# A change to a kernel

A Trainium2 kernel in raw Bass. Each change is traced through the code before it is run; then its result is given, and at the end why.

## The inputs

From the reference program:

~~~python
D_MODEL = 1024
BATCH = 1
SEQ = 256
DEPTH = 2
D_CONV = D_MODEL // 2
D_POOL = D_MODEL // 2
CONV_K = 31
POOL_WINDOWS = (2, 4, 8, 16)
N_POOL_GROUPS = len(POOL_WINDOWS)
POOL_GROUP = D_POOL // N_POOL_GROUPS
POOL_OUT_GROUP = D_MODEL // N_POOL_GROUPS
N_BRANCHES = 2
D_IN = 2 * D_CONV + D_POOL + N_BRANCHES * D_MODEL
N_EXPERT_GROUPS = 4
EXPERTS_PER_GROUP = 8
N_EXPERTS = N_EXPERT_GROUPS * EXPERTS_PER_GROUP
TOP_K = 2
D_EXPERT = D_MODEL // 4
N_MOD = 6
EPS = 1e-6
HEAD_DIM = 64
N_HEADS = D_MODEL // HEAD_DIM
SWA_Q_HEADS = N_HEADS // 2
SWA_KV_HEADS = max(1, SWA_Q_HEADS // 4)
MOBA_HEADS = N_HEADS - SWA_Q_HEADS
SWA_WIDTH = SWA_Q_HEADS * HEAD_DIM
SWA_KV_WIDTH = SWA_KV_HEADS * HEAD_DIM
MOBA_WIDTH = MOBA_HEADS * HEAD_DIM
MIX_WIDTH = SWA_WIDTH + MOBA_WIDTH
IN_COLS = SWA_WIDTH + 2 * SWA_KV_WIDTH + 3 * MOBA_WIDTH
SWA_WINDOW = 128
SWA_BLOCK = 128
MOBA_BLOCK = 256
MOBA_TOPK = 3
MOBA_Q_CHUNK = 128
T5_BUCKETS = 32
T5_MAX_DIST = 128
N_MOD_2 = 9
def setup_inputs(seed=0):
    out = dict(first_inputs(seed))
    for name, value in second_inputs(seed + 1).items():
        if name != "x":
            out[name + "_2"] = value
    return out
def setup_inputs(seed=0):
    import zlib
    import numpy as np
    out = dict(_drawn_inputs(seed))
    spreads = {}
    factors = {'conv_b': 4.547,
     'conv_ln_g': 3.743,
     'conv_ln_b': 7.085,
     'b_conv_out': 5.677,
     'b_router_group': 27.118,
     'b_router_expert': 6.597,
     'mix_b_in_2': 5.396,
     'attn_sinks_2': 4.4,
     'group_gain_2': 7.184,
     'ada_b_2': 2.836}
    for name, (base, spread) in spreads.items():
        noise = np.random.default_rng([zlib.crc32(name.encode()), seed]).standard_normal(out[name].shape)
        drawn = base * np.exp(spread * noise) if base else spread * noise
        out[name] = __import__('jax').numpy.asarray(drawn.astype(out[name].dtype))
    for name, factor in factors.items():
        out[name] = (out[name] * factor).astype(out[name].dtype)
    return out
~~~

## The kernel

This version passes the check below. Parts that the changes do not touch are left out, as marked.

~~~python
import math
from contextlib import ExitStack
import numpy as np
import concourse.bass as bass
from concourse import mybir
F32 = mybir.dt.float32
F32R = mybir.dt.float32r
ALU = mybir.AluOpType
ACT = mybir.ActivationFunctionType
X = mybir.AxisListType.X
P = 128
T = 256
D = 1024
KD = D // P
TH = T // P
# ... lines 16 to 23 left out
GRP = 4
EPG = 8
NE = GRP * EPG
# ... lines 27 to 35 left out
RING = 4
BUF = 3 * KD * 256
COLS = 768
AC = COLS // P
ARENA = 10560
WINDOWS_MAX = T // P
SLOTS = GRP * P
# ... lines 43 to 46 left out
EXPERT_1 = [16 + e for e in range(28)] + [45, 46, 48, 50]
# ... lines 48 to 54 left out
AHEAD_2 = [29, 31, 32]
FFN_2B = [30] + [33 + e for e in range(10)]
UNITS_2 = 40
assert UNITS_1 % RING == 0 and UNITS_2 % RING == 0
# ... lines 59 to 65 stand in the diff
NR_1 = 92
ROWS_2 = dict(ada=(0, 72), pre=(72, 24), post=(96, 24))
NR_2 = 120
ROWS_3 = dict(q=(0, 4), k=(4, 1), qb=(5, 4), kb=(9, 4), gain=(13, 8))
NR_3 = 21
ROW_LOADS = 9
# ... lines 72 to 78 stand in the diff
def build(nc, a, out, scratch):
    with ExitStack() as ctx:
        def sb(name, shape):
# ... lines 82 to 93 stand in the diff
        acc = sb("acc", [P, 2, COLS])
        std = sb("std", [P, 2 * T])
        rstd = std
        ident = sb("ident", [P, P])
        ones = sb("ones", [P, P])
# ... lines 99 to 102 left out
        mod = sb("mod", [P, 72])
# ... lines 104 to 112 left out
        before = sb("before", [P, P])
# ... lines 114 to 116 left out
        cslot = sb("cslot", [P, WINDOWS_MAX, NE])
        stat = sb("stat", [P, 4, 8])
        ps = ctx.enter_context(nc.psum_tensor("ps", [P, 8, 512], F32))
        wsp = nc.alloc_sbuf_tensor_at("wsp", [P, SPLITS, 2, PIECE], F32R, offset=arena_at)
        at = arena_at + 4 * SPLITS * 2 * PIECE
# ... lines 122 to 131 left out
        ga, at = carve(0, KD, T)
        gb, at = carve(at, KD, T)
        vpad, at = carve(at, KC, PAD + T)
        cv, at = carve(at, KC, T)
        sg, at = carve(at, KC, T)
        upad, at = carve(at, KC, UPAD + T)
        w1, at = carve(at, KC, UPAD + T)
        w2, at = carve(at, KC, UPAD + T)
        assert at <= ARENA
        hg, at = carve(0, WINDOWS_MAX, KD * SLOTS)
        hg = hg.rearrange("p w (k s) -> p w k s", k=KD)
        gsel, _ = carve(at, WINDOWS_MAX, TH * SLOTS)
        gsel = gsel.rearrange("p w (h s) -> p w h s", h=TH)
        yg, at = carve(at, WINDOWS_MAX, D)
        gselT, at = carve(at, WINDOWS_MAX, GRP * T)
        gselT = gselT.rearrange("p w (g t) -> p w g t", g=GRP)
        actT, at = carve(at, 2, WINDOWS_MAX * 2 * P)
        actT = actT.rearrange("p s (w c n) -> p s w c n", w=WINDOWS_MAX, c=2)
        assert at <= ARENA + 2 * KD * T
        htok = tA.rearrange("p k t -> p (k t)").rearrange("p (h d) -> p h d", h=TH)
        hsg = nc.alloc_sbuf_tensor_at("hsg", [P, 2, KD, SLOTS], F32R, offset=arena_at)
# ... lines 153 to 162 stand in the diff
        qb, at = carve(at, 4, T)
        kb, at = carve(at, 4, T)
        vb, at = carve(at, TH, 2 * T)
        yT, at = carve(at, KD, T)
        sc, at = carve(at, 4, 384)
        pr, at = carve(at, 4, 384)
        pt, at = carve(at, 2, 384)
        assert at <= ARENA
        landed = [(sem(f"landed{i}"), sem(f"landed_low{i}")) for i in range(RING)]
        free = [(sem(f"free{i}"), sem(f"free_low{i}")) for i in range(RING)]
        small = [sem("small1"), sem("small2")]
        rows_in, rows_read = sem("rows_in"), sem("rows_read")
        first_in, consts, init_t, init_v, bias_w, bias_r, bias_m, out_s, out_e, fin = (
            sem(n) for n in "first_in consts init_t init_v bias_w bias_r bias_m out_s out_e fin".split())
        arrived, all_in, layer_go = sem("arrived"), sem("all_in"), sem("layer_go")
        cleared = [sem(n) for n in NAMES] + [sem(n) for n in ("act_own", "dve_own", "pool_own", "pe_own")]
        S = Named(**{n: s for n, s in zip(NAMES, cleared)})
# ... lines 180 to 194 left out
        def wait_landed(eng, blk, l, unit, extra=0, parts=(0, 1)):
            for part in parts:
                eng.wait_ge(landed[unit % RING][part], (turn(blk, l, unit) + extra + 1) * (32, 16)[part])
        def release(eng, unit, parts=(0, 1)):
            for part in parts:
                eng.sem_inc(free[unit % RING][part], 1)
        def units_in(u):
            return u - 1 if u >= AHEAD else 1
        def boundary(eng, own, n, clears=False):
            eng.drain().then_inc(arrived, 1)
            if clears:
                eng.wait_ge(arrived, (n + 1) * 4)
                eng.sem_inc(all_in, 1)
                first, last = cleared[0].num, cleared[-1].num
                assert last - first == len(cleared) - 1
                eng.sem_clear(range(first, last + 1))
# ... lines 211 to 213 left out
        def w3(unit):
            return ring[:, unit % RING, :].rearrange("p (g k n) -> p g k n", g=3, k=KD)
        def wada(unit):
            return ring[:, unit % RING, :].rearrange("p (k n) -> p k n", k=KD)
        def wdown(unit):
            return ring[:, unit % RING, 2 * KD * 256:].rearrange("p (c n) -> p c n", c=2)
        def piece(unit, n):
# ... lines 221 to 226 stand in the diff
            return v.rearrange("p (g k n) -> p g k n", g=2, k=2) if n < 4 else v
        def row(v, blk_rows, name, i=0, n=1):
            at = blk_rows[name][0] + i
            return v[:, at:at + n]
        vA, vB = vec[:, 0, :], vec[:, 1, :]
        @block.sync
        def _(sp):
            def acquire(blk, l, unit, extra=0, parts=(0, 1)):
                for part in parts:
                    sp.wait_ge(free[unit % RING][part], turn(blk, l, unit) + extra + 1)
            def send(unit, i, dst, src):
                sp.dma_start(dst, src).then_inc(landed[unit % RING][i // 2], 16)
# ... lines 239 to 248 left out
            def ahead_unit(blk, l, u):
                unit = (AHEAD_1, AHEAD_2)[blk][u]
                cols = slice(u * COLS, (u + 1) * COLS)
# ... lines 252 to 256 left out
                with sp.Else():
# ... lines 258 to 260 left out
                    else:
                        sp.sem_inc(landed[unit % RING][0], 32)
                        sp.sem_inc(landed[unit % RING][1], 16)
            def group_unit(blk, l, unit, w, groups):
# ... lines 265 to 267 left out
                for g, col in enumerate(groups):
                    cols = slice(col * 256, (col + 1) * 256)
                    last = g == len(groups) - 1
                    parts = ((0, KD),) if not last or len(groups) == 3 else (
                        ((0, 4), (4, 8)) if len(groups) == 2 else THIRDS)
                    for k0, k1 in parts:
                        send(unit, i, w3(unit)[:, g, k0:k1, :], kpn(wl, cols, k0, k1))
# ... lines 275 to 286 stand in the diff
                    send(unit, g, w3(unit)[:, g], w[bass.ds(l, 1), f, :, bass.ds(e * 256, 256)].rearrange(
                        "a (k p) n -> p (a k) n", p=P))
                acquire(1, l, unit, extra, (1,))
                send(unit, 2, wdown(unit), a.ffn_w_down_2[bass.ds(l, 1), f, bass.ds(e * 256, 256), :].rearrange(
# ... lines 291 to 307 left out
            def rows_2(l):
                lc = bass.ds(l, 1)
                def put(dst, src):
                    sp.dma_start(dst, src).then_inc(rows_in, 16)
# ... lines 312 to 349 left out
            with sp.Fori(0, L) as l:
# ... lines 351 to 364 left out
                for half in range(2):
                    cols = slice(half * 512, half * 512 + 512)
# ... lines 367 to 424 left out
        def _(pe):
# ... lines 426 to 447 left out
            def vectors(n_a, n_b):
                pe.transpose(ps[:, 4, 0:n_a], stg[0:n_a, 0, :], ident[0:n_a, 0:n_a])
                pe.transpose(ps[:, 4, 128:128 + n_b], stg[0:n_b, 1, :], ident[0:n_b, 0:n_b]).then_inc(S.vec_t, 1)
                pe.wait_ge(S.vec_t, 1)
                pe.sem_inc(rows_read, 1)
            def thrice(dst, slot, n, w, v_hi, v_lo, start, stop):
                hi, lo = (w(split_part(slot, part, n)) for part in range(2))
# ... lines 455 to 457 left out
            def gate_up(at, count, ready=None):
                for q in range(4):
                    pe.wait_ge(S.wlo, count + q + 1)
                    for k in (2 * q, 2 * q + 1):
                        if ready is not None:
                            pe.wait_ge(S.hl, ready + k + 1)
# ... lines 464 to 469 left out
                    last.then_inc(S.wused, 1)
            def down(at, count, slot, first, final):
                for c in range(2):
                    pe.wait_ge(S.wlo, count + c + 1)
                    for d in range(KD):
                        last = thrice(ps[:, 4 + d // 2, d % 2 * T:(d % 2 + 1) * T], (at + c) % SPLITS, 4 + c,
                                      lambda w: w[:, d * P:(d + 1) * P],
                                      asp[:, slot, 0, c, :], asp[:, slot, 1, c, :],
                                      start=(first and c == 0 and d % 2 == 0), stop=(final and c == 1))
                    last.then_inc(S.wused, 1)
# ... lines 480 to 573 stand in the diff
            pe.wait_ge(consts, 4)
            pe.transpose(ps[:, 4, 0:24], stg[0:24, 0, :], ident[0:24, 0:24]).then_inc(init_t, 1)
            mm(ps[0:NH, 5, 0:384], rt[0:BUCKETS, 0:NH], rt[0:BUCKETS, 16:400], start=True, stop=True
               ).then_inc(init_t, 1)
# ... lines 578 to 586 left out
            for i in range(NH // 2):
                if i >= 4:
                    pe.wait_ge(bias_m, i - 3)
                mm(ps[:, 4 + i % 4, :], act[:].rearrange("p a b t -> p (a b t)")[:, 0:P],
                   ring[:, 3, i * 512:(i + 1) * 512], start=True, stop=True).then_inc(init_t, 1)
# ... lines 592 to 596 left out
            with pe.Fori(0, L) as l:
# ... lines 598 to 603 left out
                for i in range(14):
                    u, g = divmod(i, 3)
                    unit = WIN_1[u]
                    if g != 1:
                        wait_landed(pe, 0, l, unit, parts=(g // 2,))
                    if i == 13:
                        wait_landed(pe, 0, l, unit, parts=(1,))
# ... lines 611 to 700 left out
                mm(ps[:, 4, 2 * GRP:3 * GRP], ones[:], og[:, 1, :], start=False, stop=True).then_inc(S.rank, 1)
                def gather(nw):
                    for w in range(nw):
                        for g in range(GRP):
                            for hf in range(TH):
                                last = pe.transpose(ps[:, 6 + g // 2, g % 2 * T + hf * P:g % 2 * T + (hf + 1) * P],
                                                    gsel[:, w, hf, g * P:(g + 1) * P], ident[:])
                        last.then_inc(S.gt_t, 1)
                        for k in range(KD):
                            n = w * KD + k
# ... lines 711 to 717 stand in the diff
                    pe.wait_ge(S.cs_t, 1)
                    for w in range(nw):
                        for g in range(GRP):
                            for hf in range(TH):
                                at = w * NE + g * EPG
                                last = mm(ps[:, 4, at:at + EPG], gsel[:, w, hf, g * P:(g + 1) * P],
                                          rt[:, 184 + hf * EPG:184 + (hf + 1) * EPG], start=(hf == 0),
                                          stop=(hf == TH - 1))
                    last.then_inc(S.cs, 1)
                    pe.wait_ge(S.gathl if nw == 1 else S.gath, KD * nw)
# ... lines 728 to 742 left out
            with pe.Fori(0, L) as l:
# ... lines 744 to 746 left out
                for f in range(2):
# ... lines 748 to 751 left out
                    def dn(e, at, count, done, first=False, final=False):
                        pe.wait_ge(S.act, done)
                        down(at, count, (base + e) % 2, first, final)
                    if f:
                        pe.wait_ge(S.prod, base)
                    gate_up(0, pb, KD * f)
                    pe.wait_ge(S.prod, base + 1)
# ... lines 759 to 834 left out
                    for i in range(NH + 3):
# ... lines 836 to 851 left out
                        if t >= 0:
# ... lines 853 to 857 left out
                            bank = t // 2 % 2
# ... lines 859 to 883 left out
        def _(eng):
            own = Own(eng, act_own)
            act_ = nc.scalar.activation
            def squares(n, src, ready, first, each=1):
                for k in range(KD):
                    if ready is not None:
                        eng.wait_ge(ready, first + k * each)
                    act_(tA[:, k, :], src(k), ACT.Square).then_inc(S.sq, 1)
# ... lines 892 to 895 left out
            def shift(p, at, mods, split=False):
                eng.wait_ge(S.ada_mod, units_in(mods - 1))
                for k in range(KD):
                    eng.wait_ge(S.hn, KD * p + k + 1)
                    act_(hsp[:, 0, k, :] if split else h[:, k, :], h[:, k, :], ACT.Identity,
                         bias=mod[:, at + k:at + k + 1]).then_inc(S.h, 1)
            def xk(k):
                return x[:, k, :]
            def high(at, count, l, unit, n, extra=0):
                if n in (0, 4):
                    wait_landed(eng, 1, l, unit, extra, (n // 4,))
                if not isinstance(count, int) or count >= SPLITS:
                    eng.wait_ge(S.wused, count - SPLITS + 1)
                act_(split_part(at % SPLITS, 0, n), piece(unit, n), ACT.Identity).then_inc(S.whi, 1)
            def gate_silu(slot, count):
                eng.wait_ge(S.wused, count)
                act_(silu[:, slot, :, :], ps[:, 0:2, 0:T], ACT.Silu).then_inc(S.sil, 1)
            def high_act(slot, count, pieces=None):
                eng.wait_ge(S.prod, count)
                if pieces is not None:
                    eng.wait_ge(S.wused, pieces)
                act_(asp[:, slot, 0], silu[:, slot, :, :], ACT.Identity).then_inc(S.ph, 1)
            def gather(nw):
                for w in range(nw):
                    eng.wait_ge(S.gt_t, w + 1)
                    for j in range(2):
                        act_(gselT[:, w, 2 * j:2 * j + 2, :], ps[:, 6 + j, :].rearrange("p (g t) -> p g t", g=2),
                             ACT.Identity).then_inc(S.gt, 1)
                    for k in range(KD):
                        eng.wait_ge(S.gath_t, w * KD + k + 1)
                        act_(hsg[:, 0, k, :] if nw == 1 else hg[:, w, k, :], ps[:, k % 4, :], ACT.Identity
# ... lines 927 to 964 stand in the diff
            eng.wait_ge(init_v, 1)
            act_(fvec[:], ps[:, 4, 16:24], ACT.Identity).then_inc(init_v, 1)
            eng.wait_ge(bias_w, 1)
            eng.dma_start(scratch, ga.rearrange("p k t -> p (k t)")[0:NH, 0:384]).then_inc(bias_r, 16)
            boundary(eng, own, 0)
            with eng.Fori(0, L) as l:
# ... lines 971 to 978 left out
                for pair in range(2):
                    eng.wait_ge(S.proj, 5 + pair)
                    eng.wait_ge(S.upad, 1)
                    act_(upad[:, 2 * pair:2 * pair + 2, UPAD:], ps[:, pair, :].rearrange("p (c t) -> p c t", c=2),
                         ACT.Identity).then_inc(S.ev, 1)
                for i in range(6, 14):
                    eng.wait_ge(S.proj, i + 1)
                    gate, j = (ga, i - 6) if i < 10 else (gb, i - 10)
                    act_(gate[:, 2 * j:2 * j + 2, :], ps[:, i % 4, :].rearrange("p (c t) -> p c t", c=2),
                         ACT.Sigmoid).then_inc(S.ev, 1)
                    if i == 10:
                        for c in range(KC):
                            eng.wait_ge(S.lnc, c + 1)
                            act_(sg[:, c, :], cv[:, c, :], ACT.Square).then_inc(S.lnq, 1)
# ... lines 993 to 1026 left out
            with eng.Fori(0, L) as l:
                squares(0, xk, None, 0)
                root(0)
                for f in range(2):
                    base, pb, units = UNITS_FF * f, PIECES_FF * f, (FFN_2A, FFN_2B)[f]
                    step = 2 - f
                    def hi(at, e, n, i=None):
                        count, extra = (pb + at, 0) if i is None else (i * 24 + pb + at, i * step)
# ... lines 1035 to 1085 left out
                    for n, (dst, c0, bank, name) in enumerate(tiles):
                        eng.wait_ge(S.mm, n + 1)
                        cs = range(1 if name == "k" else 2)
# ... lines 1089 to 1124 left out
        def _(eng):
# ... lines 1126 to 1151 left out
            def keep_ahead(n, bank):
                eng.wait_ge(S.ada_sum, n)
                v_.tensor_copy(ahead[:], ps[:, bank, 0:AHEAD * AC]).then_inc(S.ada_mod, 1)
# ... lines 1155 to 1211 left out
            with eng.Fori(0, L) as l:
# ... lines 1213 to 1298 left out
                slot = rt[:, 280:280 + 2 * WINDOWS_MAX].rearrange("p (w h) -> p w h", h=TH)
# ... lines 1300 to 1318 left out
                v_.tensor_tensor(dg.rearrange("p (h n) -> p h n", h=TH), lg[:, :, 0:GRP], wide(gmax, GRP),
                                 ALU.subtract).then_inc(S.log, 1)
# ... lines 1321 to 1348 left out
                v_.tensor_tensor(d2, m2, m1, ALU.subtract).then_inc(S.log, 1)
# ... lines 1350 to 1355 left out
                for hf in range(TH):
                    own.link(v_.tensor_scalar(cm8[:, hf, :], o1[:, hf, :], wa[:, hf:hf + 1], None, ALU.mult))
                    last = v_.scalar_tensor_tensor(cm8[:, hf, :], o2[:, hf, :], wb[:, hf:hf + 1], cm8[:, hf, :],
                                                   ALU.mult, ALU.add)
                    if hf == 0:
                        own(last)
                last.then_inc(S.cs_t, 1)
# ... lines 1363 to 1376 stand in the diff
                        for k in steps if ada is not None else ():
                            ada(k, k + 2)
                    if nw == 1:
                        for k in range(KD):
                            eng.wait_ge(S.gath, k + 1)
                            v_.tensor_tensor(hsg[:, 1, k, :], ps[:, k % 4, :], hsg[:, 0, k, :].bitcast(F32),
                                             ALU.subtract).then_inc(S.gathl, 1)
                    def weigh(e):
                        eng.wait_ge(S.sil, e + 1)
# ... lines 1386 to 1404 stand in the diff
                        elif e == 2:
                            ada_mod(7, ROWS_1["ada"][0], 3)
                            eng.wait_ge(S.ada_mod, units_in(7))
# ... lines 1408 to 1431 stand in the diff
                    experts(2)
                after_moe, own.n = own.n, before_moe
                with eng.Else():
                    experts(1)
                assert own.n == after_moe
# ... lines 1437 to 1442 left out
            with eng.Fori(0, L) as l:
                def mod2(n):
                    ada_mod(n, 0, 3)
                def post(n, j, factor, gate_at, ready=None):
# ... lines 1447 to 1450 left out
                    for k in range(KD):
                        v_.scalar_tensor_tensor(h[:, k, :], ps[:, 4 + k // 2, k % 2 * T:k % 2 * T + T],
                                                gs[:, k:k + 1], rstd[:, 0:T], ALU.mult, ALU.mult
                                                ).then_inc(S.post, 1)
# ... lines 1455 to 1457 left out
                for f in range(2):
                    base, pb, units = UNITS_FF * f, PIECES_FF * f, (FFN_2A, FFN_2B)[f]
                    def lo(at, e, n, i=None):
# ... lines 1461 to 1542 left out
                    for i in range(NH + 1):
                        if i < NH:
                            st = stat[:, i % 4, :]
                            bank = ps[:, 4 + i % 2, :]
# ... lines 1547 to 1580 left out
        def _(eng):
# ... lines 1582 to 1600 left out
            with eng.Fori(0, L) as l:
# ... lines 1602 to 1606 left out
                src = upad
                for s in range(KC):
                    dst = (w1, w2)[s % 2]
# ... lines 1610 to 1612 left out
                    src = dst
                own.wait()
                for g, w in enumerate(WINDOWS):
                    s = (w1, w2)[g % 2]
                    own(g_.tensor_tensor(w1[:, g, UPAD:2 * UPAD], s[:, g, UPAD:2 * UPAD], invc[:, g, :], ALU.mult))
                    own(g_.tensor_scalar(w1[:, g, 2 * UPAD:], s[:, g, 2 * UPAD:], 1.0 / w, 1.0, ALU.mult, ALU.mult))
                own.wait()
                g_.tensor_tensor(w1[:, :, UPAD:], w1[:, :, UPAD:], upad[:, :, UPAD:], ALU.subtract
                                 ).then_inc(S.pooled, 1)
                for j in range(4):
# ... lines 1623 to 1628 stand in the diff
                for n in range(3):
                    for k in range(KD):
                        eng.wait_ge(S.post, KD * n + k + 1)
                        g_.tensor_tensor(x[:, k, :], x[:, k, :], h[:, k, :], ALU.add).then_inc(S.xp, 1)
# ... lines 1633 to 1665 left out
~~~

## The check

Each version is built for the chip and then run in the instruction-level simulator with its race detector on. The run must end, and the outputs must be finite and agree with the reference within bounds. A version can fail by a data race, a semaphore race, a deadlock, NaN or inf, wrong values, a read of memory that it has not written, or a refusal by the build. The simulator fills memory that was never written with NaN and refuses most reads of bytes that still belong to an earlier tile.

## Change 1, to the kernel above

~~~diff
--- before.py
+++ after.py
@@ -59,7 +59,12 @@
 PIECE = 1024
 SPLITS = 3
 PIECES_FF = 6 * UNITS_FF
-PIECE_1 = 2 * 256
+HIGHS = 4
+def up_piece(e, j):
+    return j + (4 + 6 * (e - 1) if e else 0)
+def down_piece(e, j):
+    return j + (8 + 6 * e if e < NE - 1 else 4 + 6 * e)
+PIECES_1 = down_piece(NE - 1, 2)
 WIN_GROUPS = [[0, 2, 1], [3, 4, 5], [6, 7, 8], [9, 10, 11], [12, 13]]
 ROWS_1 = dict(norm1=(0, 8), ada=(8, 48), conv_b=(56, 4), ln_g=(60, 4), ln_b=(64, 4), out_b=(68, 8),
               pool_s=(76, 8), norm2=(84, 8))
@@ -72,7 +77,7 @@
 SMALL_1, SMALL_2 = 4, 5
 NAMES = ("vec_t vec ada_acc ada_sum ada_mod sq sum std rstd hn h proj ev v conv ln1 lnc lnq ln2 lnd lnr lnz lns "
          "upad pooled yb_t yb ya_t ya mix o_t xm log_t log ada_part lexp pad ht_t ht sel rank route gath_t gath "
-         "gt_t gt cs_t cs gathl whi wlo wused prod ph hl gu sil act at_t at down yg sc_t xs xe mm qk vv S sc nm e p T pt pv y yn post xp end").split()
+         "gt_t gt cs_t cs gathl whi wlo wused prod ph hl atl sil act at_t at yg sc_t xs xe mm qk vv S sc nm e p T pt pv y yn post xp end").split()
 class Named(dict):
     def __getattr__(self, name):
         return self[name]
@@ -82,12 +87,14 @@
             return ctx.enter_context(nc.sbuf_tensor(name, shape, F32))
         def sem(name):
             return ctx.enter_context(nc.semaphore(name))
+        ring_at = nc.sbuf_base
         ring = sb("ring", [P, RING, BUF])
         x = sb("x", [P, KD, T])
         arena_at = nc.sbuf_base
         arena = sb("arena", [P, ARENA + 2 * KD * T])
         h = arena[:, ARENA:ARENA + KD * T].rearrange("p (k t) -> p k t", k=KD)
         tA = arena[:, ARENA + KD * T:].rearrange("p (k t) -> p k t", k=KD)
+        silu_at = nc.sbuf_base
         silu = sb("silu", [P, 2, 2, T])
         act = sb("act", [P, 2, 2, T])
         bias = sb("bias", [P, NH, T])
@@ -153,10 +160,13 @@
         at_yg = WINDOWS_MAX * KD * SLOTS
         at_gt = at_yg + WINDOWS_MAX * D
         at_act = at_gt + WINDOWS_MAX * GRP * T
-        free_at = (at_yg + D, at_gt + GRP * T, at_act + 2 * WINDOWS_MAX * 2 * P)
-        assert ARENA + KD * T <= free_at[2] and free_at[2] + 2 * PIECE_1 <= ARENA + 2 * KD * T
-        wsg = [nc.alloc_sbuf_tensor_at(f"wsg{i}", [P, 2, 2, 256], F32R, offset=arena_at + 4 * v)
-               for i, v in enumerate(free_at)]
+        act_r = nc.alloc_sbuf_tensor_at("act_r", [P, 2, 2, 2 * P], F32R, offset=arena_at + 4 * at_act)
+        free_at = [arena_at + 4 * v for v in (at_yg + D, at_gt + GRP * T, at_act + 8 * P)] + [silu_at + 4 * 2 * T]
+        assert ARENA + KD * T <= at_act + 8 * P and at_act + 8 * P + PIECE <= ARENA + 2 * KD * T
+        wsg = [nc.alloc_sbuf_tensor_at(f"wsg{i}", [P, PIECE], F32R, offset=v) for i, v in enumerate(free_at)]
+        silu_1 = silu[:].rearrange("p a b t -> p (a b t)")[:, 0:2 * T].rearrange("p (a t) -> p a t", a=2)
+        act_1 = act[:].rearrange("p a b t -> p (a b t)")[:, 2 * T:].rearrange("p (a t) -> p a t", a=2)
+        ring_lo = nc.alloc_sbuf_tensor_at("ring_lo", [P, RING, BUF], F32R, offset=ring_at)
         qa, at = carve(0, 4, T)
         ka, at = carve(at, 1, T)
         va, at = carve(at, TH, P)
@@ -221,6 +231,21 @@
             if n < 4:
                 return w3(unit)[:, 0:2, 2 * n:2 * n + 2, :]
             return wdown(unit)[:, n - 4, :]
+        def piece_of(n):
+            if n < 4:
+                return 0, n
+            i, j = divmod(n - 4, 6)
+            if i == NE - 1:
+                return i, 4 + j
+            return (i + 1, j) if j < 4 else (i, j)
+        def low_piece(unit, j):
+            r = ring_lo[:, unit % RING, :]
+            if j < 4:
+                return r.rearrange("p (g k n) -> p g k n", g=3, k=KD)[:, 0:2, 2 * j:2 * j + 2, :]
+            return r[:, 2 * KD * 256:].rearrange("p (c n) -> p c n", c=2)[:, j - 4, :]
+        def high_piece(slot, j, view=None):
+            v = wsg[slot][:] if view is None else wsg[slot][:].bitcast(view)
+            return v.rearrange("p (g k n) -> p g k n", g=2, k=2) if j < 4 else v
         def split_part(slot, part, n, view=None):
             v = wsp[:, slot, part, :]
             v = v if view is None else v.bitcast(view)
@@ -275,12 +300,13 @@
                         i += 1
             def expert_unit(blk, l, unit, e, extra=0):
                 acquire(blk, l, unit, extra, (0,))
+                n = KD * 256
                 for g, w in enumerate((a.w_expert_gate, a.w_expert_up)):
-                    send(unit, g, w3(unit)[:, g], w[bass.ds(l, 1), bass.ds(e, 1)].rearrange(
-                        "a b (k p) n -> p (a b k) n", p=P))
+                    send(unit, g, ring[:, unit % RING, g * n:(g + 1) * n], w[bass.ds(l, 1), bass.ds(e, 1)].rearrange(
+                        "a b (p k) n -> p (a b k n)", k=KD))
                 acquire(blk, l, unit, extra, (1,))
-                send(unit, 2, wdown(unit), a.w_expert_down[bass.ds(l, 1), bass.ds(e, 1)].rearrange(
-                    "a b (k p) n -> p (a b k) n", p=P))
+                send(unit, 2, ring[:, unit % RING, 2 * n:], a.w_expert_down[bass.ds(l, 1), bass.ds(e, 1)].rearrange(
+                    "a b (p c) n -> p (a b c n)", c=2))
             def ffn_unit(l, f, unit, e, extra=0):
                 acquire(1, l, unit, extra, (0,))
                 for g, w in enumerate((a.ffn_w_gate_2, a.ffn_w_up_2)):
@@ -480,94 +506,103 @@
             def free_after(s, count, unit):
                 pe.wait_ge(s, count)
                 release(pe, unit)
-            def free_behind(count, unit, following, first=False):
-                pe.wait_ge(S.down, count)
-                release(pe, unit, (0, 1) if first else (1,))
-                if following is not None:
-                    release(pe, following, (0,))
             def experts(l, nw):
-                def up(e, k0, k1):
+                def up(e, j0, j1):
                     unit = EXPERT_1[e]
-                    if k0 == 0:
+                    if j0 == 0:
                         if nw == 2:
                             wait_landed(pe, 0, l, unit, parts=(0,))
                         need = e - 1 if nw == 1 else e
                         if need > 0:
                             pe.wait_ge(S.act, need)
                     g = e // EPG
-                    if nw == 1:
-                        for k in range(k0, k1):
-                            n = KD * e + k
-                            w, dst = wsg[n % SPLITS], ps[:, e % 2, :]
-                            hi, lo = (hsg[:, part, k, g * P:(g + 1) * P] for part in range(2))
+                    for j in range(j0, j1):
+                        n = up_piece(e, j)
+                        if nw == 1:
                             pe.wait_ge(S.wlo, n + 1)
-                            mm(dst, hi, w[:, 0], start=(k == 0), stop=False)
-                            mm(dst, lo, w[:, 0], start=False, stop=False)
-                            mm(dst, hi, w[:, 1], start=False, stop=(k == KD - 1)).then_inc(S.wused, 1)
-                        return
-                    for k in range(k0, k1):
-                        for w in range(nw):
-                            last = mm(ps[:, e % 2 if nw == 1 else w, :], hg[:, w, k, g * P:(g + 1) * P],
-                                      w3(unit)[:, 0:2, k, :], start=(k == 0), stop=(k == KD - 1))
-                    if k1 == KD:
-                        last.then_inc(S.gu, 1)
+                        for k in (2 * j, 2 * j + 1):
+                            if nw == 1:
+                                hi, lo = (hsg[:, part, k, g * P:(g + 1) * P] for part in range(2))
+                                w_hi = high_piece(n % HIGHS, j)[:, :, k % 2, :]
+                                w_lo = low_piece(unit, j)[:, :, k % 2, :]
+                                dst = ps[:, e % 2, :]
+                                mm(dst, hi, w_hi, start=(k == 0), stop=False)
+                                mm(dst, lo, w_hi, start=False, stop=False)
+                                last = mm(dst, hi, w_lo, start=False, stop=(k == KD - 1))
+                            else:
+                                for w in range(nw):
+                                    last = mm(ps[:, w, :], hg[:, w, k, g * P:(g + 1) * P], w3(unit)[:, 0:2, k, :],
+                                              start=(k == 0), stop=(k == KD - 1))
+                        last.then_inc(S.wused, 1)
                 def turn_act(e):
                     pe.wait_ge(S.act, e + 1)
                     if e:
-                        pe.wait_ge(S.at, e)
-                    if e % EPG == 0 and e:
+                        pe.wait_ge(S.atl if nw == 1 else S.at, e)
+                    if nw == 2 and e % EPG == 1 and e > EPG:
                         pe.wait_ge(S.xs, 4 * (e // EPG))
                     for w in range(nw):
+                        src = act_1[:, e % 2, :] if nw == 1 else act[:, e % 2, w, :]
                         for c in range(2):
                             last = pe.transpose(ps[:, 2, (2 * w + c) * P:(2 * w + c + 1) * P],
-                                                act[:, e % 2, w, c * P:(c + 1) * P], ident[:])
+                                                src.rearrange("p (q c) -> p c q", c=2)[:, c, :], ident[:])
                     last.then_inc(S.at_t, 1)
                 def down_slots(e):
                     unit = EXPERT_1[e]
-                    wait_landed(pe, 0, l, unit, parts=(1,))
-                    pe.wait_ge(S.at, e + 1)
+                    if nw == 2:
+                        wait_landed(pe, 0, l, unit, parts=(1,))
+                    pe.wait_ge(S.atl if nw == 1 else S.at, e + 1)
                     if e % EPG == 0 and e:
                         pe.wait_ge(S.yg, e // EPG)
-                    for w in range(nw):
-                        for c in range(2):
+                    first, final = e % EPG == 0, e % EPG == EPG - 1
+                    for c in range(2):
+                        p = down_piece(e, c)
+                        if nw == 1:
+                            pe.wait_ge(S.wlo, p + 1)
+                            hi, lo = (act_r[:, e % 2, part, c * P:(c + 1) * P] for part in range(2))
                             for n in range(2):
-                                last = mm(ps[:, 4 + 2 * w + n, :], actT[:, e % 2, w, c, :],
-                                          wdown(unit)[:, c, n * 512:(n + 1) * 512],
-                                          start=(e % EPG == 0 and c == 0), stop=(e % EPG == EPG - 1 and c == 1))
-                    last.then_inc(S.down, 1)
-                    if nw == 1:
-                        pe.wait_ge(S.down, e + 1)
-                        release(pe, unit, (1,))
-                    else:
-                        free_behind(e + 1, unit, EXPERT_1[e + 1] if e + 1 < NE else None, e == 0)
+                                cols = slice(n * 512, (n + 1) * 512)
+                                w_hi, w_lo = high_piece(p % HIGHS, 4)[:, cols], low_piece(unit, 4 + c)[:, cols]
+                                dst = ps[:, 4 + n, :]
+                                mm(dst, hi, w_hi, start=(first and c == 0), stop=False)
+                                mm(dst, lo, w_hi, start=False, stop=False)
+                                last = mm(dst, hi, w_lo, start=False, stop=(final and c == 1))
+                        else:
+                            for w in range(nw):
+                                for n in range(2):
+                                    last = mm(ps[:, 4 + 2 * w + n, :], actT[:, e % 2, w, c, :],
+                                              wdown(unit)[:, c, n * 512:(n + 1) * 512],
+                                              start=(first and c == 0), stop=(final and c == 1))
+                        last.then_inc(S.wused, 1)
                 def scatter(g):
                     pe.wait_ge(S.yg, g + 1)
-                    if g == 0 or g == GRP - 1:
+                    if nw == 2 and (g == 0 or g == GRP - 1):
                         pe.wait_ge(S.ada_mod, units_in(7) + (g > 0))
                     for p in range(4):
                         if 4 * g + p >= 2:
                             pe.wait_ge(S.xs, 4 * g + p - 1)
+                        bank = 6 + p % 2 if nw == 1 else 3 - p % 2
                         for c in range(2):
                             for w in range(nw):
                                 at = (2 * p + c) * P
-                                last = mm(ps[:, 3 - p % 2, c * T:(c + 1) * T], yg[:, w, at:at + P],
+                                last = mm(ps[:, bank, c * T:(c + 1) * T], yg[:, w, at:at + P],
                                           gselT[:, w, g, :], start=(w == 0), stop=(w == nw - 1))
                         last.then_inc(S.sc_t, 1)
-                up(0, 0, KD)
+                up(0, 0, 4)
                 for e in range(NE):
                     if e + 1 < NE:
-                        up(e + 1, 0, KD // 2)
+                        up(e + 1, 0, 2)
                     turn_act(e)
                     if e + 1 < NE:
-                        up(e + 1, KD // 2, KD)
+                        up(e + 1, 2, 4)
                     down_slots(e)
                     if e == 1:
                         ada_sum(7 - AHEAD, (7 - AHEAD) % 2, 3)
                     if e in AHEAD_SUM:
                         u = AHEAD_SUM[e]
                         ada_sum(8 - AHEAD + u, (8 - AHEAD + u) % 2, 3, u * AC)
-                    if e % EPG == EPG - 1:
-                        scatter(e // EPG)
+                    if e and e % EPG == 0:
+                        scatter(e // EPG - 1)
+                scatter(GRP - 1)
             for b in range(3):
                 release(pe, b)
             pe.wait_ge(first_in, 16 * 7)
@@ -711,7 +746,8 @@
                             if n >= 4:
                                 pe.wait_ge(S.gathl if nw == 1 else S.gath, n - 3)
                             for hf in range(TH):
-                                last = mm(ps[:, k % 4, :], htok[:, hf, k * P:(k + 1) * P], gsel[:, w, hf, :],
+                                last = mm(ps[:, k % 4, :], htok[:, hf, :].rearrange("p (q k) -> p k q", k=KD)[:, k, :],
+                                          gsel[:, w, hf, :],
                                           start=(hf == 0), stop=(hf == TH - 1))
                             last.then_inc(S.gath_t, 1)
                         pe.wait_ge(S.gt, 2 * w + 2)
@@ -927,38 +963,42 @@
                              ).then_inc(S.gath, 1)
             def experts(l, nw):
                 def silu_slots(e):
+                    eng.wait_ge(S.wused, up_piece(e, 3) + 1)
                     if nw == 1:
-                        eng.wait_ge(S.wused, KD * (e + 1))
-                    else:
-                        eng.wait_ge(S.gu, e + 1)
+                        act_(silu_1[:, e % 2, :], ps[:, e % 2, 0:256], ACT.Silu).then_inc(S.sil, 1)
+                        return
                     for w in range(nw):
-                        last = act_(silu[:, e % 2, w, :], ps[:, e % 2 if nw == 1 else w, 0:256], ACT.Silu)
+                        last = act_(silu[:, e % 2, w, :], ps[:, w, 0:256], ACT.Silu)
                     last.then_inc(S.sil, 1)
                 def high_parts(n0, n1):
-                    for n in range(n0, min(n1, KD * NE) if nw == 1 else n0):
-                        e, k = divmod(n, KD)
-                        if k == 0:
-                            wait_landed(eng, 0, l, EXPERT_1[e], parts=(0,))
-                        if n >= SPLITS:
-                            eng.wait_ge(S.wused, n - SPLITS + 1)
-                        act_(wsg[n % SPLITS][:, 0], w3(EXPERT_1[e])[:, 0:2, k, :], ACT.Identity).then_inc(S.whi, 1)
+                    for n in range(n0, min(n1, PIECES_1) if nw == 1 else n0):
+                        e, j = piece_of(n)
+                        if j in (0, 4):
+                            wait_landed(eng, 0, l, EXPERT_1[e], parts=(j // 4,))
+                        if n >= HIGHS:
+                            eng.wait_ge(S.wused, n - HIGHS + 1)
+                        act_(high_piece(n % HIGHS, j), piece(EXPERT_1[e], j), ACT.Identity).then_inc(S.whi, 1)
                 def results(e):
-                    eng.wait_ge(S.down, e + 1)
+                    eng.wait_ge(S.wused, down_piece(e, 1) + 1)
                     for w in range(nw):
                         last = act_(yg[:, w, :].rearrange("p (n m) -> p n m", n=2), ps[:, 4 + 2 * w:6 + 2 * w, :],
                                     ACT.Identity)
                     last.then_inc(S.yg, 1)
-                high_parts(0, KD + 2)
+                high_parts(0, up_piece(0, 3) + HIGHS)
                 for e in range(NE):
+                    done = up_piece(e, 3) + HIGHS
                     silu_slots(e)
-                    high_parts(KD * e + 10, KD * e + 11)
+                    high_parts(done, done + 2)
                     if e and e % EPG == 0:
                         results(e - 1)
-                    high_parts(KD * e + 11, KD * e + 15)
+                    high_parts(done + 2, up_piece(e + 1, 1) + HIGHS)
                     eng.wait_ge(S.at_t, e + 1)
-                    act_(actT[:, e % 2, 0:nw], ps[:, 2, 0:nw * 256].rearrange("p (w c n) -> p w c n", w=nw, c=2),
-                         ACT.Identity).then_inc(S.at, 1)
-                    high_parts(KD * e + 15, KD * e + 18)
+                    if nw == 1:
+                        act_(act_r[:, e % 2, 0, :], ps[:, 2, 0:2 * P], ACT.Identity).then_inc(S.at, 1)
+                    else:
+                        act_(actT[:, e % 2, 0:nw], ps[:, 2, 0:nw * 256].rearrange("p (w c n) -> p w c n", w=nw, c=2),
+                             ACT.Identity).then_inc(S.at, 1)
+                    high_parts(max(done + 2, up_piece(e + 1, 1) + HIGHS), up_piece(e + 1, 3) + HIGHS)
                 results(NE - 1)
             eng.wait_ge(init_t, 1)
             act_(cvec[:], ps[:, 4, 0:16], ACT.Silu).then_inc(init_v, 1)
@@ -1363,14 +1403,11 @@
                 def experts(nw):
                     def low_parts(n0, n1, ada=None):
                         steps = iter(range(0, KD, 2))
-                        for n in range(n0, min(n1, KD * NE) if nw == 1 else n0):
-                            e, k = divmod(n, KD)
-                            v, w = w3(EXPERT_1[e])[:, 0:2, k, :], wsg[n % SPLITS]
+                        for n in range(n0, min(n1, PIECES_1) if nw == 1 else n0):
+                            e, j = piece_of(n)
                             eng.wait_ge(S.whi, n + 1)
-                            v_.tensor_tensor(w[:, 1], v, w[:, 0].bitcast(F32), ALU.subtract).then_inc(S.wlo, 1)
-                            if k == KD - 1:
-                                eng.wait_ge(S.wlo, n + 1)
-                                release(eng, EXPERT_1[e], (0,))
+                            v_.tensor_tensor(low_piece(EXPERT_1[e], j), piece(EXPERT_1[e], j),
+                                             high_piece(n % HIGHS, j, F32), ALU.subtract).then_inc(S.wlo, 1)
                             for k in steps if ada is not None else ():
                                 ada(k, k + 2)
                                 break
@@ -1386,19 +1423,44 @@
                         if e >= 2:
                             eng.wait_ge(S.at_t, e - 1)
                         for w in range(nw):
-                            last = v_.scalar_tensor_tensor(act[:, e % 2, w, :], silu[:, e % 2, w, :],
-                                                           cslot[:, w, e:e + 1],
+                            to = act_1[:, e % 2, :] if nw == 1 else act[:, e % 2, w, :]
+                            gate = silu_1[:, e % 2, :] if nw == 1 else silu[:, e % 2, w, :]
+                            last = v_.scalar_tensor_tensor(to, gate, cslot[:, w, e:e + 1],
                                                            ps[:, e % 2 if nw == 1 else w, 256:512],
                                                            ALU.mult, ALU.mult)
                         last.then_inc(S.act, 1)
+                    def low_turned(e):
+                        eng.wait_ge(S.at, e + 1)
+                        v_.tensor_tensor(act_r[:, e % 2, 1, :], ps[:, 2, 0:2 * P], act_r[:, e % 2, 0, :].bitcast(F32),
+                                         ALU.subtract).then_inc(S.atl, 1)
+                    def add_group(g):
+                        for p in range(4):
+                            eng.wait_ge(S.sc_t, 4 * g + p + 1)
+                            if g:
+                                eng.wait_ge(S.xs, 4 * g + p - 3)
+                            bank = 6 + p % 2 if nw == 1 else 3 - p % 2
+                            for c in range(2):
+                                k = 2 * p + c
+                                last = v_.scalar_tensor_tensor(x[:, k, :], ps[:, bank, c * T:(c + 1) * T],
+                                                               mod[:, 40 + k:41 + k], x[:, k, :],
+                                                               ALU.mult, ALU.add)
+                                if c == 0:
+                                    own(last)
+                            last.then_inc(S.xs, 1)
                     eng.wait_ge(S.cs, 1)
                     own.link(v_.tensor_copy(cslot[:, 0:nw, :], ps[:, 4, 0:nw * NE].rearrange("p (w n) -> p w n", w=nw)))
-                    low_parts(0, KD + 2)
-                    for e in range(NE + 1):
+                    low_parts(0, up_piece(0, 3) + HIGHS)
+                    for e in range(NE):
                         ada = None
-                        if e < NE:
-                            weigh(e)
-                            low_parts(KD * e + 10, KD * e + 11)
+                        added = e // EPG - 1 if e % EPG == 1 and e > EPG else None
+                        weigh(e)
+                        if nw == 2 and added is not None:
+                            add_group(added)
+                        low_parts(up_piece(e, 3) + HIGHS, up_piece(e + 1, 1) + HIGHS)
+                        if nw == 1:
+                            low_turned(e)
+                            if added is not None:
+                                add_group(added)
                         if e == 0:
                             def ada(k0, k1):
                                 ada_unit(0, l, ADA_1[7], 7 - AHEAD, (7 - AHEAD) % 2, cvec, 0, k0, k1)
@@ -1408,24 +1470,9 @@
                         elif e in AHEAD_AT:
                             def ada(k0, k1, u=AHEAD_AT[e], n=8 - AHEAD + AHEAD_AT[e]):
                                 ada_unit(0, l, AHEAD_1[u], n, n % 2, cnext, 0, k0, k1)
-                        elif e == NE:
-                            keep_ahead(8, 3)
-                        if e and e % EPG == 0:
-                            g = e // EPG - 1
-                            for p in range(4):
-                                eng.wait_ge(S.sc_t, 4 * g + p + 1)
-                                if g:
-                                    eng.wait_ge(S.xs, 4 * g + p - 3)
-                                for c in range(2):
-                                    k = 2 * p + c
-                                    last = v_.scalar_tensor_tensor(x[:, k, :], ps[:, 3 - p % 2, c * T:(c + 1) * T],
-                                                                   mod[:, 40 + k:41 + k], x[:, k, :],
-                                                                   ALU.mult, ALU.add)
-                                    if c == 0:
-                                        own(last)
-                                last.then_inc(S.xs, 1)
-                        if e < NE:
-                            low_parts(KD * e + 11, KD * e + 18, ada)
+                        low_parts(max(up_piece(e, 3), up_piece(e + 1, 1)) + HIGHS, up_piece(e + 1, 3) + HIGHS, ada)
+                    keep_ahead(8, 3)
+                    add_group(GRP - 1)
                 fullest = eng.value_load(most[0:1, 0:1], min_val=0, max_val=T)
                 before_moe = own.n
                 with eng.If(fullest > P):
@@ -1623,6 +1670,14 @@
                     eng.wait_ge(S.ya, 2 * j + 2)
                     g_.tensor_tensor(ga[:, 2 * j:2 * j + 2, :], ga[:, 2 * j:2 * j + 2, :], gb[:, 2 * j:2 * j + 2, :],
                                      ALU.add).then_inc(S.mix, 1)
+                for e in range(NE):
+                    eng.wait_ge(S.wused, up_piece(e, 3) + 1)
+                    release(eng, EXPERT_1[e], (0,))
+                    if e:
+                        eng.wait_ge(S.wused, down_piece(e - 1, 1) + 1)
+                        release(eng, EXPERT_1[e - 1], (1,))
+                eng.wait_ge(S.wused, down_piece(NE - 1, 1) + 1)
+                release(eng, EXPERT_1[NE - 1], (1,))
                 boundary(eng, own, l + 1)
             boundary(eng, own, L + 1)
             with eng.Fori(0, L) as l:
~~~

### Trace

1. Hunks in order.
- Constants: `HIGHS = 4`, `up_piece`, `down_piece` and `PIECES_1` replace `PIECE_1`.
- Semaphore names: `gu` and `down` go, `atl` comes.
- `ring_at` and `silu_at` are recorded.
- `act_r`, four `wsg` slots, `silu_1`, `act_1` and `ring_lo` are placed over existing bytes.
- `piece_of`, `low_piece` and `high_piece` are added.
- `expert_unit` loads rows as `(p k)` and `(p c)`.
- PE `experts`: three-pass split for gate/up and down, `wused` counts every piece, and `scatter` uses banks 6/7 for one window and is issued one expert later.
- PE `gather`: strided columns of `htok`.
- ACT `experts`: waits on `wused`, `high_parts` by piece, rounded `act_r`.
- DVE `experts`: lows written in place in the ring, `low_turned`, `add_group` moved.
- GpSimd: releases the expert units.

2. Placement. With KD=8, SLOTS=512 and WINDOWS_MAX=2, `hg` takes words 0..8192, `yg` 8192..10240, `gselT` 10240..12288 and `actT` 12288..13312. The `wsg` slots start at 9216, 11264 and 13312, each 1024 words. The third ends at 14336, below 14656, so the assert holds. The fourth starts at word 512 of `silu` and ends at word 512 of `act`. `silu_1` keeps `silu` words 0..512 and `act_1` keeps `act` words 512..1024, so these are disjoint. `hsg` is 2·8·512 = 8192 words, ending where `yg` begins. Slot 2 lies over `htok`, but ACT has already waited for every `gath_t` before it enters `experts`. No overlap is found here.

3. Does the row permutation agree? The weights put row 8p+k at partition p, chunk k. The gather takes `"p (q k) -> p k q"` at k, so partition q holds feature 8q+k. Down rows are 2p+c, and `turn_act` takes `"p (q c) -> p c q"` at c. Both pairs match. The DMA shapes are [128, 2048] on both sides for all three sends.

4. Do piece numbers match PE's order? PE issues up 0 (pieces 0..3), up 1 (4..7), down 0 (8, 9), up 2 (10..13), down 1 (14, 15). `up_piece(2,0)` = 10 and `down_piece(1,0)` = 14. At the end, up 31 is 184..187, down 30 is 188, 189 and down 31 is 190, 191, giving `PIECES_1` = 192. `piece_of(190)` gives i=31, j=0 and returns (31, 4). The numbering is consistent.

5. Are the operands legal? The in-place low reads `piece` and `high_piece(..., F32)` and writes the same ring elements at the same positions, all in SBUF. `low_turned` has one PSUM input, `ps[:, 2, ...]`, and one SBUF input, which respects the one-PSUM-input limit in the Trainium skill's PSUM page. GpSimd gains only waits and increments.

6. First trips of the pipeline with one window. ACT does highs 0..6 and DVE does lows 0..6. PE completes up 0, `wused` = 4. ACT issues silu 0, then high 7 (needs `wused` 4) and high 8 (needs 5). PE's up 1 j=0 needs `wlo` 5, which exists. DVE weighs 0 and does lows 7 and 8. PE turns expert 0, ACT writes `act_r`, and DVE's `low_turned(0)` gives `atl` 1. Highs 9 and 10 need `wused` 6 and 7. Down 0 needs `wlo` 9 and 10. This trip moves. At e=1, highs 11..14 need `wused` 8..11; 11 is up 2 j=0, which needs `act` 1 and `wlo` 11, both present. It also moves.

7. A group boundary, e=8, one window. ACT's `results(7)` waits `wused` ≥ `down_piece(7,1) + 1` = 52, reached by down 7, and increments `yg` to 1. PE at e=8 issues up 9 first half, turns 8, issues up 9 second half and down 8 (`wused` reaches 58), and then runs `if e and e % EPG == 0: scatter(e // EPG - 1)`, so `scatter(0)`.

8. Can `scatter(0)` finish? For p=0 and p=1 nothing about `xs` is asked. For p=2, `if 4 * g + p >= 2: pe.wait_ge(S.xs, 4 * g + p - 1)` asks `xs` ≥ 1. The wait is not conditional on `nw`. The increment is `last.then_inc(S.xs, 1)` in `add_group`. DVE calls `add_group(0)` when `e % EPG == 1 and e > EPG`, so at e=9. With one window it stands after `weigh(9)`, `low_parts(...)` and `low_turned(9)`.

9. What do those three need while PE stands in `scatter(0)`? `weigh(9)` needs `sil` 10, and silu 9 needs `wused` ≥ `up_piece(9,3) + 1` = 56, which is reached. `low_parts` runs from 55+4 = 59 up to `up_piece(10,1)` + 4 = 59+4 = 63, so pieces 59..62. Low 62 waits for `whi` 63. High 62 waits `wused` ≥ 62 − 4 + 1 = 59. `wused` 59 is the increment of piece 58, `up_piece(10,0)`, issued in `up(10, 0, 2)` at PE's e=9, after `scatter(0)` in PE's stream. PE is at the wait for `xs` 1 with `wused` = 58.

10. The cycle: PE waits for `xs` 1; DVE waits for `whi` 63 before it can reach `add_group(0)`; ACT waits for `wused` 59; PE would produce that only past its wait. A second cycle exists independently: `low_turned(9)` waits `at` ≥ 10, ACT waits `at_t` ≥ 10, and `turn_act(9)` is also PE's e=9. Each engine obeys its own stream, so no timing avoids this.

11. Could another increment of `xs` release it? No printed line outside `add_group` increments `xs`. The DVE's own waits, `4 * g + p - 3`, count exactly these additions, and `cleared` includes all of `NAMES`. Some lines are left out, but an extra increment would spoil these counts.

12. Two windows. There `add_group(0)` stands directly after `weigh(9)`, before anything that needs `turn_act(9)`. `weigh(9)` needs up 9 and `at_t` 8, both done before `scatter(0)`. That branch moves; `turn_act(9)` waits for `xs` 4, which `add_group(0)` supplies. So the stall belongs to the one-window branch, taken when no group holds more than 128 tokens (`fullest > P` false). Four groups share 256 tokens; the router bias could skew them, but one layer at or below 128 suffices.

13. Remaining places. Banks 6/7 for the one-window scatter are clear of `yg` sources 4/5 and of the turned bank 2. `results(15)` overwrites `yg` only after `wused` of down 15, later than `scatter(0)` on PE, where the skill's tensor engine page gives completion in program order. GpSimd releases wait on `wused` for both branches and would only be starved by the stall.

14. Weighing. The stall of steps 8 to 10 is certain whenever the one-window branch runs, and nothing met earlier fails. The residual doubt is whether all layers take the two-window branch. The forecast is a deadlock, with PE held in `scatter(0)` at p=2.

Verdict before the run: it deadlocks (chance of passing: 7 in 100).

### Result

The version was refused by the build.

~~~text
AssertionError: SBUF tensor ring_lo_58 offset=16481 not aligned to 32
  line 1718, in kernel: build(nc, Named(**aps), out, scratch)
  line 169, in build: ring_lo = nc.alloc_sbuf_tensor_at("ring_lo", [P, RING, BUF], F32R, offset=ring_at)
~~~

## Trying a fix

The build refuses `ring_lo` because its offset, 16481, leaves 1 modulo 32. `ring_at = nc.sbuf_base` set this off: it reads the allocator's unrounded mark before `ring` is placed. `arena_at` read the same way was accepted, since `ring` (98304 bytes) and `x` (8192) keep the mark aligned once `ring` has been rounded up; `silu_at` follows for the same reason. The repair must supply `ring`'s real start, since the lows are written in place. The mark after `ring` less its 4·RING·BUF bytes gives it, without guessing the allocator's rounding. The stall of steps 8 to 10 stands behind the refusal: with one window, `add_group` must precede `low_parts` and `low_turned`, as it already does with two, because `scatter` waits for its `xs`.

~~~diff
--- before.py
+++ after.py
@@ -88,6 +88,6 @@
         def sem(name):
             return ctx.enter_context(nc.semaphore(name))
-        ring_at = nc.sbuf_base
         ring = sb("ring", [P, RING, BUF])
+        ring_at = nc.sbuf_base - 4 * RING * BUF
         x = sb("x", [P, KD, T])
         arena_at = nc.sbuf_base
@@ -1455,11 +1455,9 @@
                         added = e // EPG - 1 if e % EPG == 1 and e > EPG else None
                         weigh(e)
-                        if nw == 2 and added is not None:
+                        if added is not None:
                             add_group(added)
                         low_parts(up_piece(e, 3) + HIGHS, up_piece(e + 1, 1) + HIGHS)
                         if nw == 1:
                             low_turned(e)
-                            if added is not None:
-                                add_group(added)
                         if e == 0:
                             def ada(k0, k1):
~~~

The subtraction gives the rounded start of `ring`, so `ring_lo` covers the same bytes. In the one-window branch `weigh(9)` needs only up 9 and `at_t` 8, both ahead of `scatter(0)`, and `add_group(0)` then supplies `xs`; the number of `own` calls is unchanged. The refusal came before most of the kernel was built, so another fault in operand forms or left-out uses of `down` and `gu` may still show. A pass is the likelier outcome. Chance of passing: 72 in 100.

The patched version passed the check.

The run confirms that `ring_lo` builds at the new base and that the patched version passes; it was not run on a chip. The patch cures the refusal; that `ring_lo` then begins exactly where `ring` begins assumes no padding behind `ring`. The stall was never run, so the second hunk is not proven alone. "must precede `low_parts`" is too strong: lows 59 to 61 could stay ahead, since high 61 needs `wused` 58; the patch puts them behind `add_group(0)` without need. "needs only up 9 and `at_t` 8" omits ACT's `at_t` 9, also before `scatter(0)`.

## Why change 1 failed

The message gives the rule: the builder's assertion checks the start address of a placed tensor. `ring_lo` must also begin where `ring` begins, since `low_piece` is meant to overwrite the bytes that `piece` reads. Before the change no printed line placed anything over `ring`; the printed placements were counted from `arena_at`, a base read behind tensors of round size.

On a chip. The build refuses this version, so no program exists and nothing reaches a chip.

The trace in hindsight. Step 2 went wrong by omission. It added up word offsets inside `arena` and `silu` but never tested `ring_at = nc.sbuf_base`, which step 1 had only listed. A base read before an allocation was taken for the address that the tensor receives. The print showed the difference: `arena_at` and `silu_at` follow tensors of round size, while `ring_at` stood before the first printed one, where nothing printed fixes the alignment.

Step 5 took "the same ring elements" for granted on that basis, and step 14's "nothing met earlier fails" is false, because the build stops first.

The deadlock of steps 8 to 10 was not run. Its numbers recount correctly: low 62 needs high 62, which needs `wused` 59 while PE holds at 58. The patched version lacks that cycle, because `add_group(0)` now directly follows `weigh(9)` in both branches.

To carry over. When a change lays an alias over an existing tensor by a recorded allocator base, check that the base is the address the tensor really gets, above all when it is read before that tensor's own allocation, where the base may not yet be aligned.
